# A change to a kernel

A Trainium2 kernel in raw Bass for eight cores. Each change is traced through the code before it is run; then its result is given, and at the end why.

## The inputs

From the reference program:

~~~python
D_MODEL = 2048
BATCH = 8
SEQ = 2048
DEPTH = 1
CHUNK = 64
SUB_CHUNK = 16
N_SUB = CHUNK // SUB_CHUNK
A_HEADS = 8
A_HEAD_DIM = 128
A_WIDTH = A_HEADS * A_HEAD_DIM
B_HEADS = 4
B_KEY_DIM = 128
B_VAL_DIM = 256
B_KEY_WIDTH = B_HEADS * B_KEY_DIM
B_VAL_WIDTH = B_HEADS * B_VAL_DIM
GK_RANK = 16
GATE_LOGIT_NORMALIZER = 16.0
IN_WIDTH = 4 * A_WIDTH + 2 * B_KEY_WIDTH + 2 * B_VAL_WIDTH + GK_RANK + 2 * D_MODEL
FFN_HIDDEN = -(-(8 * D_MODEL) // (3 * 256)) * 256
N_MOD = 6
EPS = 1e-6
kernel_name = "hgrn2_gla_parallel_hybrid_adaln"
def setup_inputs(seed: int = 0) -> dict:
    key = jax.random.key(seed)
    ks = jax.random.split(key, 20)
    D, L = D_MODEL, DEPTH
    def nrm(k, shape, s):
        return jax.random.normal(k, shape, jnp.float32) * s
    return {
        "x": nrm(ks[0], (BATCH, SEQ, D), 1.0),
        "c": nrm(ks[1], (BATCH, D), 1.0),
        "w_ada": nrm(ks[2], (L, D, N_MOD * D), 0.5 * D ** -0.5),
        "b_ada": nrm(ks[3], (L, N_MOD * D), 0.01),
        "norm1_w": 1.0 + nrm(ks[4], (L, D), 0.02),
        "w_in": nrm(ks[5], (L, D, IN_WIDTH), D ** -0.5),
        "w_gk2": nrm(ks[6], (L, GK_RANK, B_KEY_WIDTH), GK_RANK ** -0.5),
        "b_gk2": nrm(ks[7], (L, B_KEY_WIDTH), 0.01),
        "lb_param": nrm(ks[8], (L + 1, A_WIDTH), 0.5),
        "a_norm_w": 1.0 + nrm(ks[9], (L, A_HEAD_DIM), 0.02),
        "b_norm_w": 1.0 + nrm(ks[10], (L, B_VAL_DIM), 0.02),
        "w_up_a": nrm(ks[11], (L, A_WIDTH, D), A_WIDTH ** -0.5),
        "w_up_b": nrm(ks[12], (L, B_VAL_WIDTH, D), B_VAL_WIDTH ** -0.5),
        "w_o": nrm(ks[13], (L, D, D), D ** -0.5),
        "norm2_w": 1.0 + nrm(ks[14], (L, D), 0.02),
        "w_ffn_in": nrm(ks[15], (L, D, 2 * FFN_HIDDEN), D ** -0.5),
        "w_ffn_out": nrm(ks[16], (L, FFN_HIDDEN, D), FFN_HIDDEN ** -0.5),
        "final_norm_w": 1.0 + nrm(ks[17], (D,), 0.02),
    }
~~~

## The kernel

This version passes the check below. Parts that the changes do not touch are left out, as marked.

~~~python
import numpy as np
import concourse.bass as bass
import concourse.mybir as mybir
from concourse.bass_utils import run_bass_kernel_spmd
from contextlib import ExitStack
F32 = mybir.dt.float32
BF16 = mybir.dt.bfloat16
AF = mybir.ActivationFunctionType
ALU = mybir.AluOpType
D = 2048
T = 2048
ST = 1024
NST = T // ST
EPS = 1e-6
UNIT = 512
KB = 1024
NSLOT = 6
GK = 4
MPLAIN = 2
SM_BADA = 0
SM_N1 = 96
SM_N2 = 112
SM_NF = 128
SM_LB0 = 144
SM_LB1 = 152
SM_ANW = 160
SM_BNW = 161
SM_BGK = 163
SM_C = 167
SM_LO = 183
NSM = 184
TABLE = {AF.Tanh: 'S', AF.Silu: 'S', AF.Ln: 'L', AF.Exp: 'L'}
class Tl:
    def __init__(self, base, name, off, ncols, dtype, parts=128, p0=0, keys=None, gran=0):
        self.base, self.name, self.off, self.ncols, self.dtype = base, name, off, ncols, dtype
        self.parts, self.p0, self.fixed, self.gran = parts, p0, keys, gran
        self.esz = 2 if dtype == BF16 else 4
        size = ncols * self.esz
        if name == 'PS':
            ap = base[p0:p0 + parts, :]
            if dtype == BF16:
                ap = ap.bitcast(BF16)
            self.ap = ap[:, off // self.esz:off // self.esz + ncols]
            self.keys = keys
            return
        ap = base[p0:p0 + parts, off // 4:(off + size + 3) // 4]
        if dtype == BF16:
            ap = ap.bitcast(BF16)
        self.ap = ap
        unit = gran or UNIT
        self.keys = keys or tuple((name, unit, u) for u in range(off // unit, (off + size - 1) // unit + 1))
    def cols(self, lo, hi, p0=None, parts=None):
        return Tl(self.base, self.name, self.off + lo * self.esz, hi - lo, self.dtype,
                  self.parts if parts is None else parts, self.p0 if p0 is None else p0, self.fixed, self.gran)
class Key:
    def __init__(self, ap, keys):
        self.ap, self.keys = ap, keys
# ... lines 58 to 60 left out
LAT = {'pe': 0.21, 'act': 0.12, 'dve': 0.10, 'pool': 0.15}
class Graph:
    def __init__(self, nc, es):
        self.nc, self.es = nc, es
        self.eng = {'pe': nc.tensor, 'act': nc.scalar, 'dve': nc.vector, 'pool': nc.gpsimd, 'sp': nc.sync}
        self.ops = []
        self.lastw = {}
        self.readers = {}
        self.K = 0.0
        self.nsem = 0
    def newsem(self, name):
        self.nsem += 1
        return self.es.enter_context(self.nc.semaphore(f"{name}_{self.nsem}"))
    def op(self, eng, fns, reads=(), writes=(), cost=0.2, key=0.0, dsem=None, nbytes=0, table=None, after=(), lag=0.0):
        o = Op()
        o.lag = lag
        o.idx = len(self.ops)
        o.eng, o.cost, o.dsem, o.nbytes, o.table = eng, cost, dsem, nbytes, table
        o.fns = fns if isinstance(fns, (list, tuple)) else [fns]
        o.key = self.K + key + 1e-6 * o.idx
        preds = {}
        for t in reads:
            for k in t.keys:
                w = self.lastw.get(k)
                if w is not None:
                    preds[w] = 2
                if k[0] == 'PS':
                    for r in self.readers.get(k, ()):
                        if self.ops[r].eng != eng:
                            preds.setdefault(r, 1)
        for t in writes:
            for k in t.keys:
                w = self.lastw.get(k)
                if w is not None:
                    preds.setdefault(w, 1)
                for r in self.readers.get(k, ()):
                    preds.setdefault(r, 1)
        for a in after:
            preds.setdefault(a.idx, 1)
        preds.pop(o.idx, None)
        for t in reads:
            for k in t.keys:
                self.readers.setdefault(k, []).append(o.idx)
        for t in writes:
            for k in t.keys:
                self.lastw[k] = o.idx
                self.readers[k] = []
        o.preds = preds
        self.ops.append(o)
        return o
# ... lines 111 to 216 left out
def build_nc(trace=None):
    nc = bass.Bass("TRN2", target_bir_lowering=False)
    def din(name, shape):
        return nc.dram_tensor(name, list(shape), F32, kind="ExternalInput").ap()
# ... lines 221 to 227 left out
    w_ada_d = din("w_ada_l", [64, 128, 2048])
    w_in_d = din("w_in_l", [56, 128, 2048])
# ... lines 230 to 237 left out
    outT = nc.dram_tensor("outT", [16, 128, T], F32, kind="ExternalOutput").ap()
    with ExitStack() as es:
        g = Graph(nc, es)
        SBb = es.enter_context(nc.sbuf_tensor("SB", [128, 207 * KB // 4], F32))
        PSb = [es.enter_context(nc.psum_tensor(f"PS{i}", [128, 512], F32)) for i in range(8)]
        def sb(off, n, dt, parts=128):
            return Tl(SBb, 'SB', off, n, dt, parts)
        def bank(i, dt=F32):
            return Tl(PSb[i], 'PS', 0, 512 if dt == F32 else 1024, dt, keys=(('PS', i),))
        o = 0
        def const(n, dt, gran=0):
            nonlocal o
            t = Tl(SBb, 'SB', o, n, dt, gran=gran)
            if gran:
                t = Tl(SBb, 'SB', o, n, dt, keys=None, gran=gran)
            o += (n * t.esz + 63) // 64 * 64
            return t
# ... lines 255 to 279 left out
        WOF = 16 * KB
        HT = 44 * KB
        MG = 76 * KB
        Y = 108 * KB
        Z = 140 * KB
        def ring(off, n, cols, dt):
            esz = 2 if dt == BF16 else 4
            tiles = [sb(off + i * cols * esz, cols, dt) for i in range(n)]
            st = [0]
            def nxt():
                st[0] += 1
                return tiles[(st[0] - 1) % n]
            return nxt
        hT = [sb(HT + 2 * KB * k, 1024, BF16) for k in range(16)]
# ... lines 294 to 321 left out
        def dbank():
            dpos[0] += 1
            return dring[(dpos[0] - 1) % len(dring)]
        def sbank():
            spos[0] += 1
            return 4 + (spos[0] - 1) % 4
        wsem = [g.newsem("w") for _ in range(NSLOT)]
        wpos = [0]
        def isap(x):
            return isinstance(x, Tl)
        def act(out, in_, func, bias=None, scale=None, key=0.0):
            kw = {}
            if bias is not None:
                kw['bias'] = bias.ap if isap(bias) else bias
            if scale is not None:
                kw['scale'] = scale.ap if isap(scale) else scale
            aps = [x for x in (bias, scale) if isap(x)]
            n = in_.ncols
            cost = 0.19 + n * 0.000833 + 0.09 * len(aps)
            return g.op('act', lambda e: e.activation(out=out.ap, in_=in_.ap, func=func, **kw), reads=[in_] + aps,
                 writes=[out], cost=cost, key=key, table=TABLE.get(func))
        def tt(out, in0, in1, op, key=0.0, in1ap=None, outap=None, in0ap=None):
            return g.op('dve', lambda e: e.tensor_tensor(out=outap if outap is not None else out.ap,
                                                  in0=in0ap if in0ap is not None else in0.ap,
                                                  in1=in1ap if in1ap is not None else in1.ap, op=op),
                 reads=[in0, in1], writes=[out], cost=0.155 + in0.ncols * 0.00104, key=key)
        def padd(out, in0, in1, key=0.0):
            g.op('pool', lambda e: e.tensor_tensor(out=out.ap, in0=in0.ap, in1=in1.ap, op=ALU.add),
                 reads=[in0, in1], writes=[out], cost=0.3 + in0.ncols * 0.0027, key=key)
        def ts(out, in0, s1, s2, op0, op1, key=0.0):
            aps = [x for x in (s1, s2) if isap(x)]
            v1 = s1.ap if isap(s1) else s1
            v2 = s2.ap if isap(s2) else s2
            g.op('dve', lambda e: e.tensor_scalar(out=out.ap, in0=in0.ap, scalar1=v1, scalar2=v2, op0=op0, op1=op1),
                 reads=[in0] + aps, writes=[out], cost=0.16 + in0.ncols * 0.00052 + 0.05 * len(aps), key=key)
        def stt(out, in0, s, in1, op0, op1, key=0.0, accum=None):
            aps = [s] if isap(s) else []
            v = s.ap if isap(s) else s
            kw = {'accum_out': accum.ap} if accum is not None else {}
            return g.op('dve', lambda e: e.scalar_tensor_tensor(out=out.ap, in0=in0.ap, scalar=v, in1=in1.ap, op0=op0, op1=op1, **kw),
                 reads=[in0, in1] + aps, writes=[out] + ([accum] if accum is not None else []),
                 cost=0.2 + in0.ncols * 0.00104 + (0.1 if accum is not None else 0), key=key)
        def copy(out, in_, key=0.0, eng='dve', outap=None, inap=None, n=None):
            n = in_.ncols if n is None else n
            if eng == 'dve':
                f = 0.00052 if in_.name == 'SB' else 0.00104
                g.op('dve', lambda e: e.tensor_copy(out=outap if outap is not None else out.ap,
                                                    in_=inap if inap is not None else in_.ap),
                     reads=[in_], writes=[out], cost=0.155 + n * f, key=key)
            else:
                act(out, in_, AF.Copy, key=key)
        def dma(q, out, in_, sem, reads=(), writes=(), nbytes=0, key=0.0, after=(), lag=0.0):
            oa = out.ap if hasattr(out, 'keys') else out
            ia = in_.ap if hasattr(in_, 'keys') else in_
            return g.op(q, lambda e: e.dma_start(out=oa, in_=ia), reads=list(reads), writes=list(writes), dsem=sem,
                        nbytes=nbytes, cost=0.6, key=key, after=after, lag=lag)
        def memset(t, v):
            g.op('dve', lambda e: e.memset(t.ap, v), writes=[t], cost=0.1 + t.ncols * 0.001)
        def mm(fns, reads, writes, cost, key=0.0):
            g.op('pe', fns, reads=reads, writes=writes, cost=cost, key=key)
        hold = []
        def wload(src, ncols, key=0.0, after=(), lag=0.0):
            i = wpos[0] % NSLOT
            wpos[0] += 1
            t = sb(WOF + i * 4096, ncols, BF16)
            full = sb(WOF + i * 4096, 2048, BF16)
            dma('pool', t, src, wsem[i], writes=[full], nbytes=128 * ncols * 4, key=key - 20.0, after=list(after) + hold, lag=lag)
            return t
        def wpair(t, src, sem, key=0.0):
            dma('pool', t, src, sem, writes=[t], nbytes=512 * t.ncols, key=key - 20.0)
            return t
        def wload2(src, key=0.0, ncols=4096):
            wpos[0] += wpos[0] % 2
            i = wpos[0] % NSLOT
            wpos[0] += 2
            return wpair(sb(WOF + i * 4096, ncols, BF16), src, wsem[i], key)
        def H(t, hf):
            if isinstance(hf, tuple):
                return t.cols(hf[0], hf[0] + hf[1])
            return t.cols(hf * 512, hf * 512 + 512)
        def width(hf):
            return hf[1] if isinstance(hf, tuple) else 512
        def dense_half(w, acts, hf, evac, gk=GK):
            nk = len(acts)
            n = width(hf)
            p = bank(dbank()).cols(0, n)
            for k0 in range(0, nk, gk):
                ks = range(k0, min(nk, k0 + gk))
                fns = [(lambda e, k=k: e.matmul(p.ap, w.ap[:, k * 128:(k + 1) * 128], H(acts[k], hf).ap,
                                                start=(k == 0), stop=(k == nk - 1))) for k in ks]
                mm(fns, [w] + [H(acts[k], hf) for k in ks], [p], 0.000421 * n * len(ks))
                g.K += 0.000421 * n * len(ks)
            evac(hf, p)
        def product(p, w, acts, first, again=False):
            nk = len(acts)
            for k0 in range(0, nk, GK):
                ks = range(k0, min(nk, k0 + GK))
                fns = [(lambda e, k=k: e.matmul(p.ap, w.ap[:, k * 128:(k + 1) * 128], acts[k].ap,
                                                start=(first and k == 0), stop=(k == nk - 1),
                                                skip_group_check=again)) for k in ks]
                mm(fns, [w] + [acts[k] for k in ks], [p], 0.2154 * len(ks))
                g.K += 0.2154 * len(ks)
        def vtt(out, in0, in1, op, reads, writes, n, key=0.0):
            g.op('dve', lambda e: e.tensor_tensor(out=out, in0=in0, in1=in1, op=op), reads=reads, writes=writes,
                 cost=0.16 + n * 0.00052, key=key)
# ... lines 427 to 463 left out
        def rr(t, c):
            return t.ap.rearrange("p (n t) -> p n t", t=c)
# ... lines 466 to 480 left out
            def again():
                for i in range(hk):
                    mid = ev[i].cols(512, 1536)
                    s_ = sums[i].ap.rearrange("p (n c) -> p n c", n=1).broadcast_to([128, 2, 512])
                    vtt(rr(both[i], 512), rr(mid, 512), s_, ALU.add, [mid, sums[i]], [both[i]], 1024, key=-8.0)
            return bs, make, again
        def tt16(out, in0, in1, op, n):
            vtt(out.ap, in0.ap, in1.ap, op, [in0, in1], [out], n, key=-10.0)
        def dense(src, acts, evac, gk=GK, w=None):
            w = w or wload(src, len(acts) * 128)
            for hf in range(2):
                dense_half(w, acts, hf, evac, gk)
# ... lines 493 to 497 left out
        usem = [g.newsem("u") for _ in range(4)]
# ... lines 499 to 513 left out
        for t_ in persA + persB:
            memset(t_, 0.0)
        for t_, c_ in ((cm64, 64), (cm128, 128)):
            memset(t_, 1.0)
            g.op('dve', lambda e, t_=t_, c_=c_: e.memset(t_.ap.rearrange("p (n c) -> p n c", c=c_)[:, :, 0:1], 0.0),
                 writes=[t_], cost=0.1)
        def sm(c0, n=1):
            return smalls.cols(c0, c0 + n)
        tt(lbt, sm(SM_LB0, 8), sm(SM_LB1, 8), ALU.subtract)
        act(lbt, lbt, AF.Tanh, scale=0.5)
        ts(alpha, lbt, 0.25, 0.75, ALU.mult, ALU.add)
# ... lines 525 to 527 left out
        ts(bsc1, sm(SM_BADA + 16, 16), 1.0, None, ALU.add, ALU.bypass)
        def col(t, i):
            return t.cols(i, i + 1)
        def ada_chunk(m, w, key):
            stt(w, w, 1.0, cond, ALU.mult, ALU.mult, accum=col(modr, m), key=key)
        def norm_finish(acc, rs, hf):
            accs = acc if isinstance(acc, list) else [acc]
            p = bank(sbank()).cols(0, width(hf))
            mm([lambda e, n=n, a=a: e.matmul(p.ap, onesD.ap, H(a, hf).ap, start=(n == 0), stop=(n == len(accs) - 1))
                for n, a in enumerate(accs)], [onesD] + [H(a, hf) for a in accs], [p], 0.0018 * width(hf) * len(accs))
            act(H(rs, hf), p, AF.Ln, bias=EPS)
            act(H(rs, hf), H(rs, hf), AF.Exp, scale=-0.5)
        def phaseA_first():
            adar = ring(172 * KB, 8, 2048, BF16)
            asem = [g.newsem("a") for _ in range(8)]
            xall = [sb(Y + 4 * KB * k, 1024, F32) for k in range(16)]
            rs = sb(MG, 1024, F32)
            r_q = ring(MG + 4 * KB, 4, 1024, F32)
            nb = [bank(0), bank(1)]
            xl = [dma('sp', xall[k], xT[k, :, 0:ST], xsem[k], writes=[xall[k]], nbytes=1 << 19, key=-500) for k in range(16)]
            for k in range(16):
                q = r_q()
                act(q, xall[k], AF.Square, key=-300)
                for hf in range(2):
                    mm([lambda e, k=k, hf=hf, q=q: e.matmul(nb[hf].ap, onesD.ap, H(q, hf).ap, start=(k == 0), stop=(k == 15))],
                       [onesD, H(q, hf)], [nb[hf]], 0.87, key=-300)
            for hf in range(2):
                act(H(rs, hf), nb[hf], AF.Ln, bias=EPS, key=-300)
                act(H(rs, hf), H(rs, hf), AF.Exp, scale=-0.5, key=-300)
            ccol = sb(MG + 20 * KB, 16, BF16)
            act(ccol, sm(SM_C, 16), AF.Silu, key=-800)
            ws = []
            banks = [[bank(2 * j + hf) for hf in range(2)] for j in range(3)]
            hts = []
            gate = {1: 8, 2: 11}
            for kc in range(16):
                for i in range(2):
                    m = 16 * (1 - i) + kc
                    n = 2 * kc + i
                    w = adar()
                    dma('pool', w, w_adc_d[m], asem[n % 8], writes=[w], nbytes=1 << 20, key=-400 + n,
                        after=[xl[gate.get(n, 13)]] if 0 < n < 8 else ())
                    if n % 2 and n < 6:
                        ws.append(wload(w_in_d[(8, 0, 24)[n // 2]], 2048, key=-380 + n + 0.5, after=[xl[13]]))
                    p = bank(6 + i)
                    mm([lambda e, p=p, w=w, k=k: e.matmul(p.ap[:, 0:1], w.ap[:, k * 128:(k + 1) * 128], ccol.ap[:, k:k + 1],
                                                          start=(k == 0), stop=(k == 15)) for k in range(16)],
                       [w, ccol], [p], 1.0, key=-400)
                    if i == 0:
                        ts(col(a1, kc), p.cols(0, 1), col(bsc1, kc), sm(SM_N1 + kc), ALU.add, ALU.mult, key=-400)
                    else:
                        tt(col(mod, m), p.cols(0, 1), sm(SM_BADA + m), ALU.add, key=-400)
                for hf in range(2):
                    x = H(xall[kc], hf)
                    tt(x, x, H(rs, hf), ALU.mult, key=-350)
                for hf in range(2):
                    hts.append(act(H(hT[kc], hf), H(xall[kc], hf), AF.Identity, bias=col(mod, kc), scale=col(a1, kc), key=-350))
            for kc in range(16):
                for j in range(3):
                    for hf in range(2):
                        p = banks[j][hf]
                        mm([lambda e, p=p, j=j, hf=hf, kc=kc: e.matmul(p.ap, ws[j].ap[:, kc * 128:(kc + 1) * 128],
                                                                       H(hT[kc], hf).ap, start=(kc == 0), stop=(kc == 15))],
                           [ws[j], H(hT[kc], hf)], [p], 0.2154, key=-100)
            return banks, hts
        def next_squares(s, step):
            k, c = step // 4, step % 4
            x = sb((206, 15)[c % 2] * KB, 256, F32)
            rs = sb(40 * KB, 1024, F32)
            acc = rs.cols(c * 256, c * 256 + 256)
            dma('sp', x, xT[k, :, s * ST + c * 256:s * ST + c * 256 + 256], nsem[c % 2], writes=[x], nbytes=1 << 17, lag=4.0)
            if k:
                act(x, x, AF.Square, key=8)
                tt(acc, acc, x, ALU.add, key=8)
            else:
                act(acc, x, AF.Square, key=8)
            if k == 15 and c % 2:
                norm_finish(rs, rs, c // 2)
        def next_hidden(s, k):
            rs = sb(40 * KB, 1024, F32)
            n = k % 5
            x = sb((188 + 4 * n) * KB if n < 2 else MG + 4 * n * KB, 1024, F32)
            dma('sp', x, xT[k, :, s * ST:s * ST + ST], psem[1 + n], writes=[x], nbytes=1 << 19)
            for hf in range(2):
                tt(H(x, hf), H(x, hf), H(rs, hf), ALU.mult, key=8)
            for hf in range(2):
                act(H(hT[k], hf), H(x, hf), AF.Identity, bias=col(mod, k), scale=col(a1, k), key=8)
        class Hd:
            pass
        def scan(dst, src, mask):
            g.op('dve', lambda e: e.tensor_tensor_scan(out=dst.ap, data0=mask.ap, data1=src.ap, initial=0.0,
                                                       op0=ALU.mult, op1=ALU.add),
                 reads=[mask, src], writes=[dst], cost=1.22)
        def kdec(h, hf, eb, C):
            n = 512 // C
            b0, b1 = H(h.B0, hf), H(h.B1, hf)
            tt(b1, b0, eb, ALU.mult, outap=rr(b1, C), in0ap=rr(b0, C),
               in1ap=rr(eb, C)[:, :, C - 1:C].broadcast_to([128, n, C]))
            e_ = h.ebl.cols(hf * n, hf * n + n)
            copy(e_, eb, outap=e_.ap.rearrange("p (n o) -> p n o", o=1), inap=rr(eb, C)[:, :, C - 1:C], n=n)
        hcount = [0]
        def newhead(ne):
            h = Hd()
            h.B0, h.B1, h.B2, h.B5 = r_B0(), r_B1(), r_B2(), r_B5()
            h.B4 = [r_B4() for _ in range(ne)]
            h.ebl = ebl_t[hcount[0] % 3]
            hcount[0] += 1
            return h
        def vgroup(gi):
            ws = [wload(w_v_d[gi * 4 + i], 2048) for i in range(4)]
            vt = r_v[gi % 2]
            for tb in range(8):
                p = bank(dbank())
                for i in range(4):
                    fns = [(lambda e, i=i, j=j, p=p, tb=tb: e.matmul(p.ap, hT[4 * i + j].ap[:, tb * 128:(tb + 1) * 128],
                                                         ws[i].ap[:, j * 512:(j + 1) * 512],
                                                         start=(i == 0 and j == 0), stop=(i == 3 and j == 3)))
                           for j in range(4)]
                    mm(fns, [ws[i]] + [hT[4 * i + j].cols(tb * 128, tb * 128 + 128) for j in range(4)], [p], 0.2154 * 4)
                    g.K += 0.2154 * 4
                copy(vt.cols(tb * 512, tb * 512 + 512), p)
            return vt
        def frontA(i, h, pre={}):
            ebs = {}
            def ev_f(hf, p):
                th, b, eb, enb = r_th(), r_b(), r_eb(), r_enb()
                act(th, p, AF.Tanh, scale=0.5)
                act(b, th, AF.Ln, bias=col(alpha, i), scale=col(beta, i))
                scan(b, b, cm64)
                act(eb, b, AF.Exp)
                act(enb, b, AF.Exp, scale=-1.0)
                stt(H(h.B0, hf), th, 1.0, enb, ALU.subtract, ALU.mult)
                kdec(h, hf, eb, 64)
                ebs[hf] = eb
            def ev_q(hf, p):
                q = r_sq()
                act(q, p, AF.Silu)
                stt(H(h.B2, hf), q, col(nbeta, i), ebs[hf], ALU.mult, ALU.mult)
            def ev_g(hf, p):
                act(H(h.B4[0], hf), p, AF.Silu)
            for n_, c_, ev in (('f', 8 + i, ev_f), ('q', i, ev_q), ('g', 24 + i, ev_g)):
                if n_ in pre:
                    for hf in range(2):
                        ev(hf, pre[n_][hf])
                else:
                    dense(w_in_d[c_], hT, ev)
        def gk_low(after):
            dma('sp', wgk2, wgk2_d[:, :], csem[7], writes=[wgk2], nbytes=1 << 18, key=-30, after=after)
            dma('pool', wgkl, wgkl_d[:, :], csem[8], writes=[wgkl], nbytes=1 << 18, key=-30, after=after)
            copy(wg_hi, wgk2)
            tt(wg_lo, wgk2, wg_hi, ALU.subtract)
            for hf in range(2):
                p = bank(dbank())
                fns = [(lambda e, k=k, p=p, hf=hf: e.matmul(p.ap[32 * (k % 4):32 * (k % 4) + 32, :], wgkl.ap[:, k * 32:(k + 1) * 32],
                                                H(hT[k], hf).ap, start=(k < 4), stop=(k >= 12),
                                                tile_position=(0, 32 * (k % 4)))) for k in range(16)]
                mm(fns, [wgkl] + [H(t, hf) for t in hT], [p], 1.0)
                copy(gkh, p)
                stt(gkl[hf], gkh, sm(SM_LO), p, ALU.mult, ALU.add)
        def frontB(i, h):
            ebs, enbs = {}, {}
            for hf in range(2):
                p = bank(dbank())
                mm([lambda e, p=p, hf=hf, w_=w_, n_=n_: e.matmul(p.ap, w_.ap[:, i * 128:(i + 1) * 128], gkl[hf].ap,
                                                                 start=(n_ == 0), stop=(n_ == 1))
                    for n_, w_ in enumerate((wg_hi, wg_lo))], [wg_hi, wg_lo, gkl[hf]], [p], 0.43)
                b, eb, enb = r_b(), r_eb(), r_enb()
                act(b, p, AF.Exp, bias=col(nbgk, i), scale=-1.0)
                act(b, b, AF.Ln, bias=1.0)
                scan(b, b, cm128)
                act(eb, b, AF.Exp, scale=-1.0 / 16.0)
                act(enb, b, AF.Exp, scale=1.0 / 16.0)
                ebs[hf], enbs[hf] = eb, enb
            def ev_k(hf, p):
                tt(H(h.B0, hf), p, enbs[hf], ALU.mult)
                kdec(h, hf, ebs[hf], 128)
            def ev_q(hf, p):
                stt(H(h.B2, hf), p, 128.0 ** -0.5, ebs[hf], ALU.mult, ALU.mult)
            dense(w_in_d[36 + i], hT, ev_k)
            dense(w_in_d[32 + i], hT, ev_q)
            for ec in range(2):
                dense(w_in_d[48 + 2 * i + ec], hT, lambda hf, p, ec=ec: act(H(h.B4[ec], hf), p, AF.Silu))
        scount = [0, 0]
        def tail(h, C, dv, vt, vcol, pers, nw, ychunks):
            ne = dv // 128
            nch = 512 // C
            gs = 512 // dv
            ones = onesA if dv == 128 else onesB
            tb = bank(sbank(), BF16)
            fns = [(lambda e, b=b: e.transpose(tb.ap[:, b * 128:(b + 1) * 128], h.B1.ap[:, b * 128:(b + 1) * 128], ident.ap))
                   for b in range(8)]
            mm(fns, [h.B1, ident], [tb], 0.5)
            copy(h.B5, tb, eng='act')
            def stile(c):
                return r_S[(scount[0] + c // gs) % 3].cols((c % gs) * dv, (c % gs) * dv + dv)
            def sbf(c):
                return r_Sbf[(scount[1] + c // gs) % 4].cols((c % gs) * dv, (c % gs) * dv + dv)
            N = 2 * nch
            copy(stile(0), pers)
            for hf in range(2):
                sc = bank(sbank())
                fns = [(lambda e, j=j, b=4 * hf + j, sc=sc: e.matmul(
                    sc.ap[:, j * 128:(j + 1) * 128], h.B0.ap[:, b * 128:(b + 1) * 128],
                    h.B2.ap[:, b * 128:(b + 1) * 128], start=True, stop=True)) for j in range(4)]
                mm(fns, [H(h.B0, hf), H(h.B2, hf)], [sc], 0.25)
                B7 = r_B7()
                mk = m64 if C == 64 else m128
# ... lines 735 to 757 left out
                for ec in range(ne):
# ... lines 759 to 761 left out
                    for j in range(4):
# ... lines 763 to 767 left out
                        for cc in range(128 // C):
                            c = (128 // C) * b + cc
                            fns.append(lambda e, j=j, b=b, cc=cc, p=p, sb_=sbf(c).ap[:, ec * 128:ec * 128 + 128]: e.matmul(
                                p.ap[:, j * 128 + cc * C:j * 128 + cc * C + C], sb_,
                                h.B2.ap[:, b * 128 + cc * C:b * 128 + cc * C + C], start=False, stop=(cc == 128 // C - 1)))
                    mm(fns, [B7, H(h.B2, hf)] + [vt.cols((4 * hf + j) * 512 + vcol, (4 * hf + j) * 512 + vcol + dv) for j in range(4)]
                       + [sbf(nch * hf + k) for k in range(nch)], [p], 0.5)
                nb = bank(sbank())
                qs = []
                for ec in range(ne):
                    q = r_B8()
                    act(q, ob[ec], AF.Square)
                    qs.append(q)
                fns = [(lambda e, ec=ec, nb=nb, qs=qs: e.matmul(nb.ap, ones.ap, qs[ec].ap, start=(ec == 0), stop=(ec == ne - 1)))
                       for ec in range(ne)]
                mm(fns, [ones] + qs, [nb], 0.2154 * ne)
                rs = r_rs()
                act(rs, nb, AF.Ln, bias=EPS)
                act(rs, rs, AF.Exp, scale=-0.5)
                for ec in range(ne):
                    t_ = tt_tiles[ec]
                    stt(t_, ob[ec], sm(nw + ec), rs, ALU.mult, ALU.mult)
                    tt(H(ychunks[ec], hf), t_, H(h.B4[ec], hf), ALU.mult)
            scount[0] += N // gs
            scount[1] += N // gs
        ada_todo = []
        def ada_some(n):
            for _ in range(n):
                if ada_todo:
                    m = ada_todo.pop(0)
                    ada_chunk(m, wload(w_ada_d[m - 32], 2048, lag=5.0), 0.0)
                    blk = m // 16
                    tt(col(mod, m), col(modr, m), sm(SM_BADA + m), ALU.add, key=4.0)
                    if blk == 2:
                        ts(col(gt1h, m - 32), col(mod, m), 0.5, None, ALU.mult, ALU.bypass, key=4.0)
                    if blk == 4:
                        ts(col(a2, m - 64), col(mod, m), 1.0, sm(SM_N2 + m - 64), ALU.add, ALU.mult, key=4.0)
        banks, hts = phaseA_first()
        dma('pool', cst, cst_d[:, :], csem[2], writes=[cst], nbytes=384 * 512, after=hts[20:21])
        hold[:] = hts[26:27]
        ada_todo += list(range(32, 48)) + list(range(64, 80)) + list(range(48, 64)) + list(range(80, 96))
        for s in range(NST):
            tok0 = s * ST
            hs = {}
            vt = None
            for i in range(8):
                if i not in hs:
                    hs[i] = newhead(1)
                    if s == 0 and i == 0:
                        frontA(0, hs[0], {'f': banks[0], 'q': banks[1], 'g': banks[2]})
                        hs[1] = newhead(1)
                        frontA(1, hs[1])
                        hold[:] = []
                    else:
                        frontA(i, hs[i])
                if i % 4 == 0:
                    vt = vgroup(i // 4)
                tail(hs[i], 64, 128, vt, (i % 4) * 128, persA[i], SM_ANW, [yT[i]])
                if s == 0 and i > 1:
                    ada_some(2)
            gk_low(hts[31:] if s == 0 else ())
            for i in range(4):
                h = newhead(2)
                if i % 2 == 0:
                    vt = vgroup(2 + i // 2)
                frontB(i, h)
                tail(h, 128, 256, vt, (i % 2) * 256, persB[i], SM_BNW, [yT[8 + 2 * i], yT[9 + 2 * i]])
                if s == 0:
                    ada_some(3)
            c_tha = ring(172 * KB, 2, 512, F32)
            c_thb = ring(176 * KB, 4, 512, F32)
            c_a = ring(184 * KB, 4, 512, F32)
            c_b = ring(192 * KB, 2, 512, F32)
            c_s = ring(196 * KB, 4, 1024, BF16)
            cst = {}
            m_new = [sb(Z + KB * i, 512, BF16) for i in range(24)]
            m_rights, m_sums, _ = right_sides(hT, m_new[:8], [m_new[8 + 2 * i:10 + 2 * i] for i in range(8)])
            def upload(i, fc, src):
                if fc < MPLAIN:
                    return None
                n = 2 * i + fc % 2
                t = sb(Z + (24 + 2 * n) * KB, 1024, BF16)
                dma('pool', t, src[fc], usem[n], writes=[t], nbytes=1 << 19, key=-20.0)
                return t
            def merge_a(fc):
# ... lines 853 to 855 left out
                def ev_ua(hf, p):
                    pa[hf] = c_a()
                    stt(pa[hf], tha[hf], 1.0, p, ALU.add, ALU.mult)
                def ev_m(c11, c12, c21, c22):
                    tha[0], tha[1], thb[0], thb[1] = c11, c_tha(), c_thb(), c22
                    act(tha[1], c12, AF.Tanh, scale=0.5)
                    act(thb[0], c21, AF.Tanh, scale=0.5)
                    act(c11, c11, AF.Tanh, scale=0.5)
                    act(c22, c22, AF.Tanh, scale=0.5)
                if fc < MPLAIN:
                    for hf in range(2):
                        tha[hf] = c_tha()
                        act(tha[hf], plain(wp, 0, hT, hf), AF.Tanh, scale=0.5)
                    for hf in range(2):
                        thb[hf] = c_thb()
                        act(thb[hf], plain(wp, 1, hT, hf), AF.Tanh, scale=0.5)
                else:
                    if fc == MPLAIN:
                        dring[:] = list(range(8))
                    strassen(wp, 8, m_rights, c_s, c_tha, ev_m, c_thb)
                dense(w_upa_d[fc], yT[0:8], ev_ua, w=upload(0, fc, w_upa_d))
                if fc == MPLAIN - 1:
                    m_sums()
                if s == 0:
                    ada_some(2)
            mops = {}
            def merge_b(fc):
                thb, pa = cst[fc]
                def ev_ub(hf, p):
                    b_ = c_b()
                    stt(b_, thb[hf], 1.0, p, ALU.add, ALU.mult)
                    mops[fc] = tt(H(mg[fc], hf), pa[hf], b_, ALU.add)
                dense(w_upb_d[fc], yT[8:16], ev_ub, w=upload(1, fc, w_upb_d))
            merge_a(0)
            for fc in range(16):
                if fc + 1 < 16:
# ... lines 892 to 898 left out
            def xload(fc):
                dma('sp', xres[fc], xT[fc, :, tok0:tok0 + ST], xsem[fc], writes=[xres[fc]], nbytes=1 << 19, key=-40,
                    after=[mops[4 + fc]] if 5 < fc < 8 else ())
            def proj(fc, hfs, w):
                def ev(hf, p):
                    x = H(xres[fc], hf)
                    stt(x, p, col(gt1h, fc), x, ALU.mult, ALU.add)
                    q = d_q() if fc else H(accD, hf)
                    act(q, x, AF.Square)
                    if fc:
                        tt(H(accD, hf), H(accD, hf), q, ALU.add)
                for hf in hfs:
                    dense_half(w, mg, hf, ev)
            def h2half(hf):
                norm_finish(accD, rsD, hf)
                for fc in range(16):
                    t_ = d_t()
                    tt(t_, H(xres[fc], hf), H(rsD, hf), ALU.mult)
                    act(H(mg[fc], hf), t_, AF.Identity, bias=col(mod, 48 + fc), scale=col(a2, fc))
            for fc in range(16):
                xload(fc)
            for fc in range(10):
                proj(fc, (0, 1), wload(w_o_d[fc], 2048))
            def wextra(i, src):
                t = sb(HT + (24 + 4 * i) * KB, 2048, BF16)
                dma('pool', t, src, psem[6 + i], writes=[t], nbytes=1 << 20, key=-20.0)
                return t
            ws = [wextra(i, w_o_d[10 + i]) for i in range(2)] + [wload(w_o_d[fc], 2048) for fc in range(12, 16)]
            for hf in range(2):
                for i in range(6):
                    proj(10 + i, (hf,), ws[i])
                h2half(hf)
            dring[:] = [0, 1, 2, 3, 4, 5]
            dpos[0] = 0
            spos[0] = 2
            actT = [sb(172 * KB + 2 * KB * j, 1024, BF16) for j in range(12)]
# ... lines 935 to 937 left out
            rights, right_sums, right_again = right_sides(mg, t_new[:8], [t_new[8 + 2 * i:10 + 2 * i] for i in range(8)])
            acc3 = sb(MG + 22 * KB, 1024, F32)
            acc4 = sb(MG, 1024, F32)
            rs3 = sb(MG + 26 * KB, 1024, F32)
            q3 = ring(196 * KB, 4, 512, F32)
            nexta = [0]
            def hidden(j, hf, wp):
                sg = r_t()
                act(sg, plain(wp, 0, mg, hf), AF.Silu)
                tt(H(actT[j], hf), plain(wp, 1, mg, hf), sg, ALU.mult)
            def hidden2(j, wp):
                def evac(c11, c12, c21, c22):
                    sg = r_t()
                    act(sg, c12, AF.Silu)
                    act(c11, c11, AF.Silu)
                    tt(H(actT[j], 0), c21, c11, ALU.mult)
                    tt(H(actT[j], 1), c22, sg, ALU.mult)
                strassen(wp, 8, rights, r_s, r_t, evac)
            def ffn_out(q, fc, hfs, w):
                def ev(hf, p):
                    x = H(xres[fc], hf)
                    stt(x, p, col(mod, 80 + fc), x, ALU.mult, ALU.add)
                    if q == 3 and s + 1 < NST:
                        t_ = q3() if fc else H(acc3, hf)
                        act(t_, x, AF.Square)
                        if fc:
                            tt(H(acc3, hf), H(acc3, hf), t_, ALU.add)
                    elif q == 3:
                        a_ = H((acc3, acc4)[fc % 2], hf)
                        t_ = q3().cols(0, width(hf)) if fc > 1 else a_
                        act(t_, x, AF.Square)
                        act(x, x, AF.Copy, scale=sm(SM_NF + fc), key=2.5)
                        if fc > 1:
                            (padd if fc % 2 else lambda o_, a, b: tt(o_, a, b, ALU.add))(a_, a_, t_)
# ... lines 972 to 975 left out
            def act_sums(i):
                e0, e1, o0, o1 = [H(t, hf) for t in actT[2 * i:2 * i + 2] for hf in range(2)]
                for out, p_, q_ in ((e1, e1, e0), (a_t2[i], o1, e1), (a_t3[i], a_t2[i], e0), (a_t4[i], o0, a_t2[i])):
                    vtt(out.ap, p_.ap, q_.ap, ALU.subtract, [p_, q_], [out], 512)
# ... lines 980 to 991 left out
                def add(x, p, gt):
                    stt(x, p, gt, x, ALU.mult, ALU.add)
# ... lines 994 to 1007 left out
            def final(hf, late):
# ... lines 1009 to 1018 left out
                for f0 in ((4, 12, 0, 8) if n == 512 else (12, 0, 4, 8)):
# ... lines 1020 to 1023 left out
                    g.op('pool' if pl else 'dve',
                         lambda e, base=base, rsb=rsb: e.tensor_tensor(out=base, in0=base, in1=rsb, op=ALU.mult),
                         reads=xs + [H(rs3, hf)], writes=xs, cost=0.155 + 4 * n * (0.0027 if pl else 0.00104), key=late)
                    dma('sp', outT[f0:f0 + 4, :, tok0 + c0:tok0 + c0 + n].rearrange("f p t -> p f t"), base,
                        osm[f0], reads=xs, nbytes=512 * n * 4, key=late)
            for q in range(4):
                nj = 12 if q < 3 else 8
                if q == 3 and s + 1 == NST:
                    wq = []
                    for i, off in enumerate((40, 42, 188, 190, 192, 194, 204)):
                        wq.append(sb(off * KB, 1024, BF16))
                        dma('pool', wq[i], w_fo_d[i], qsem[i], writes=[wq[i]], nbytes=1 << 19, key=10.0 * i)
                if q:
                    right_again()
                for j in range(nj):
                    hc = q * 12 + j
                    if q == 0 and j == 0:
                        wps = [wload2(w_fi_d[0])]
                        wps.append(wpair(sb(HT + 24 * KB, 4096, BF16), w_fi_d[1], psem[6]))
                        wps.append(wload2(w_fi_d[2]))
                        for hf in range(2):
                            for i in range(3):
                                hidden(i, hf, wps[i])
                        right_sums()
                    elif q > 0 or j > 2:
                        hidden2(j, wload2(w_fi_d[hc]))
                    if s == 0 and q == 0:
                        ada_some(2 if j in (1, 4, 6, 8) else 0)
                    if s + 1 < NST and q > 0:
                        for _ in range(3 if q == 2 else 2):
                            if nexta[0] < 64:
                                next_squares(s + 1, nexta[0])
                                nexta[0] += 1
                if q < 3:
                    for i in range(6):
                        act_sums(i)
                    for i in range(8):
                        ffn_out2(i, wload2(w_fp_d[q, i], ncols=3072))
                elif s + 1 < NST:
                    for fc in range(10):
                        ffn_out(q, fc, (0, 1), wload(w_fo_d[fc], 1024))
                        next_hidden(s + 1, fc)
                    for fc in range(10, 16):
                        next_hidden(s + 1, fc)
                    ws = []
                    for i in range(2):
                        ws.append(sb(MG + 4 * i * KB, 1024, BF16))
                        dma('pool', ws[i], w_fo_d[10 + i], qsem[i], writes=[ws[i]], nbytes=1 << 19, key=-20.0)
                    ws += [wload(w_fo_d[fc], 1024) for fc in range(12, 16)]
                    for hf in range(2):
                        for i in range(6):
                            ffn_out(q, 10 + i, (hf,), ws[i])
                        final(hf, 2.0 + 6.0 * hf)
                else:
# ... lines 1078 to 1097 left out
def _colchunks(W):
    K, N = W.shape
    return np.ascontiguousarray(W.reshape(K // 128, 128, N // 128, 128).transpose(2, 1, 0, 3)).reshape(N // 128, 128, (K // 128) * 128)
def _blockpairs(W):
    K, N = W.shape
    A = W.reshape(K // 256, 2, 128, 2, N // 256, 128).transpose(4, 3, 1, 2, 0, 5)
    A = A.reshape(N // 256, 2, 2, 128, K // 2)
    return np.ascontiguousarray(np.stack([A[:, 1, 1], A[:, 0, 1], A[:, 1, 0], A[:, 0, 0]], axis=2)).reshape(N // 256, 128, 2 * K)
def _pcol(v):
    return np.ascontiguousarray(v.reshape(-1, 128).T)
def make_consts():
    ident = np.eye(128, dtype=np.float32)
    j = np.arange(128)[:, None]
    i = np.arange(128)[None, :]
    m64 = ((j // 64 == i // 64) & (j <= i)).astype(np.float32)
    m128 = (j <= i).astype(np.float32)
    return np.concatenate([ident, m64, m128], axis=1)
def prep_inputs(x, c, w_ada, b_ada, norm1_w, w_in, w_gk2, b_gk2, lb_param, a_norm_w, b_norm_w,
# ... lines 1116 to 1124 left out
    wgk2 = np.tile(f(w_gk2)[0], (8, 1))
# ... lines 1126 to 1167 left out
_NC_CACHE = {}
# ... lines 1169 to 1179 left out
~~~

## The check

Each version is built for the chip and then run in the instruction-level simulator with its race detector on. The run must end, and the outputs must be finite and agree with the reference within bounds. A version can fail by a data race, a semaphore race, a deadlock, NaN or inf, wrong values, a read of memory that it has not written, or a refusal by the build. The simulator fills memory that was never written with NaN and refuses most reads of bytes that still belong to an earlier tile. The race detector takes semaphore waits and drains, with what follows from them, as order. Queue order serves between TensorE's matmuls and transposes, except in the row-tile case below; on another engine it does not order a compute instruction's write after an earlier compute instruction's read, whatever the distance. It also counts as data races, when nothing orders them, two engines on one PSUM bank and 32-partition quadrant, reads included; two matmuls from different row tiles of one tiling mode into one bank and quadrant; and two Pool instructions in which different Q7 cores both read or both write the same 16 partitions, the cores being counted from each operand's start partition. A wait on an engine's compute instruction covers its earlier compute instructions. Most reads of SBUF or PSUM bytes last written under another tensor's name are refused, padding included.

## Change 1, to the kernel above

~~~diff
--- before.py
+++ after.py
@@ -17,6 +17,8 @@
 NSLOT = 6
 GK = 4
 MPLAIN = 2
+E1, E2 = 8, 13
+EARLY = ((0, 24), (1, 9), (1, 1), (2, 10), (2, 2), (3, 11), (8, 36), (9, 37), (10, 38), (11, 39))
 SM_BADA = 0
 SM_N1 = 96
 SM_N2 = 112
@@ -380,9 +382,13 @@
         def mm(fns, reads, writes, cost, key=0.0):
             g.op('pe', fns, reads=reads, writes=writes, cost=cost, key=key)
         hold = []
-        def wload(src, ncols, key=0.0, after=(), lag=0.0):
-            i = wpos[0] % NSLOT
-            wpos[0] += 1
+        nslot = [NSLOT]
+        def wload(src, ncols, key=0.0, after=(), lag=0.0, slot=None):
+            i = wpos[0] % nslot[0]
+            if slot is None:
+                wpos[0] += 1
+            else:
+                i = slot
             t = sb(WOF + i * 4096, ncols, BF16)
             full = sb(WOF + i * 4096, 2048, BF16)
             dma('pool', t, src, wsem[i], writes=[full], nbytes=128 * ncols * 4, key=key - 20.0, after=list(after) + hold, lag=lag)
@@ -537,6 +543,15 @@
                 for n, a in enumerate(accs)], [onesD] + [H(a, hf) for a in accs], [p], 0.0018 * width(hf) * len(accs))
             act(H(rs, hf), p, AF.Ln, bias=EPS)
             act(H(rs, hf), H(rs, hf), AF.Exp, scale=-0.5)
+        parts = {}
+        def dense_late(c, ev):
+            w = wload(w_in_d[c, :, E2 * 128:2048], 2048 - E2 * 128)
+            def add(hf, p):
+                part = H(parts[c], hf)
+                tt(part, p, part, ALU.add)
+                ev(hf, part)
+            for hf in range(2):
+                dense_half(w, hT[E2:], hf, add)
         def phaseA_first():
             adar = ring(172 * KB, 8, 2048, BF16)
             asem = [g.newsem("a") for _ in range(8)]
@@ -557,9 +572,49 @@
             ccol = sb(MG + 20 * KB, 16, BF16)
             act(ccol, sm(SM_C, 16), AF.Silu, key=-800)
             ws = []
-            banks = [[bank(2 * j + hf) for hf in range(2)] for j in range(3)]
+            banks = [[bank(2 * j + hf) for hf in range(2)] for j in range(2)]
             hts = []
             gate = {1: 8, 2: 11}
+            half = [sb(WOF + 8 * KB + 2 * KB * i, 1024, BF16) for i in range(8)]
+            hsem = wsem[2:6] + usem
+            ne = [0]
+            ebank = [0]
+            def early_load(i, stage, key):
+                k0, k1 = ((0, E1), (E1, E2))[stage]
+                t = half[ne[0] % 8]
+                dma('pool', t.cols(0, (k1 - k0) * 128), w_in_d[EARLY[i][1], :, k0 * 128:k1 * 128], hsem[ne[0] % 8],
+                    writes=[t], nbytes=(k1 - k0) << 16, key=key)
+                ne[0] += 1
+                return t
+            def early(i, stage, w):
+                k0, k1 = ((0, E1), (E1, E2))[stage]
+                for hf in range(2):
+                    p = bank(4 + ebank[0] % 3)
+                    ebank[0] += 1
+                    for q0 in range(k0, k1, GK):
+                        ks = range(q0, min(k1, q0 + GK))
+                        mm([lambda e, p=p, k=k: e.matmul(p.ap, w.ap[:, (k - k0) * 128:(k - k0 + 1) * 128], H(hT[k], hf).ap,
+                                                         start=(k == k0), stop=(k == k1 - 1)) for k in ks],
+                           [w] + [H(hT[k], hf) for k in ks], [p], 0.2154 * len(ks), key=-95)
+                    part = H(parts[EARLY[i][1]], hf)
+                    if stage:
+                        tt(part, p, part, ALU.add, key=-90)
+                    else:
+                        copy(part, p, key=-90)
+            for i, (h_, c_) in enumerate(EARLY):
+                parts[c_] = sb((MG + 18 * KB + 4 * KB * i) if 0 < i < 3 else Y + 4 * KB * max(0, i - 2), 1024, F32)
+            eload = {}
+            nq = [0]
+            def queue(kc):
+                m = len(EARLY)
+                n_ = {7: 2, 8: 2, 9: 2, 10: 2, 11: 2, 12: 2, 13: 2, 14: 3, 15: 3}.get(kc, 0)
+                for _ in range(n_):
+                    if nq[0] < 2 * m:
+                        st, i = nq[0] // m, nq[0] % m
+                        eload[st, i] = early_load(i, st, -400 + 2 * kc + 1.2 + 0.1 * _)
+                        early_todo.append((i, st, eload[st, i]))
+                        nq[0] += 1
+            early_todo = []
             for kc in range(16):
                 for i in range(2):
                     m = 16 * (1 - i) + kc
@@ -567,9 +622,9 @@
                     w = adar()
                     dma('pool', w, w_adc_d[m], asem[n % 8], writes=[w], nbytes=1 << 20, key=-400 + n,
                         after=[xl[gate.get(n, 13)]] if 0 < n < 8 else ())
-                    if n % 2 and n < 6:
-                        ws.append(wload(w_in_d[(8, 0, 24)[n // 2]], 2048, key=-380 + n + 0.5, after=[xl[13]]))
-                    p = bank(6 + i)
+                    if n < 2:
+                        ws.append(wload(w_in_d[(8, 0)[n]], 2048, key=-380 + 2 * n + 1.5, after=[xl[13]]))
+                    p = bank(7)
                     mm([lambda e, p=p, w=w, k=k: e.matmul(p.ap[:, 0:1], w.ap[:, k * 128:(k + 1) * 128], ccol.ap[:, k:k + 1],
                                                           start=(k == 0), stop=(k == 15)) for k in range(16)],
                        [w, ccol], [p], 1.0, key=-400)
@@ -582,13 +637,16 @@
                     tt(x, x, H(rs, hf), ALU.mult, key=-350)
                 for hf in range(2):
                     hts.append(act(H(hT[kc], hf), H(xall[kc], hf), AF.Identity, bias=col(mod, kc), scale=col(a1, kc), key=-350))
-            for kc in range(16):
-                for j in range(3):
+                for j in range(2):
                     for hf in range(2):
                         p = banks[j][hf]
                         mm([lambda e, p=p, j=j, hf=hf, kc=kc: e.matmul(p.ap, ws[j].ap[:, kc * 128:(kc + 1) * 128],
                                                                        H(hT[kc], hf).ap, start=(kc == 0), stop=(kc == 15))],
                            [ws[j], H(hT[kc], hf)], [p], 0.2154, key=-100)
+                queue(kc)
+                while early_todo and (early_todo[0][1] == 0 or kc >= E2 - 1):
+                    early(*early_todo.pop(0))
+            assert not early_todo and nq[0] == 2 * len(EARLY)
             return banks, hts
         def next_squares(s, step):
             k, c = step // 4, step % 4
@@ -669,6 +727,8 @@
                 if n_ in pre:
                     for hf in range(2):
                         ev(hf, pre[n_][hf])
+                elif c_ in parts:
+                    dense_late(c_, ev)
                 else:
                     dense(w_in_d[c_], hT, ev)
         def gk_low(after):
@@ -703,7 +763,10 @@
                 kdec(h, hf, ebs[hf], 128)
             def ev_q(hf, p):
                 stt(H(h.B2, hf), p, 128.0 ** -0.5, ebs[hf], ALU.mult, ALU.mult)
-            dense(w_in_d[36 + i], hT, ev_k)
+            if 36 + i in parts:
+                dense_late(36 + i, ev_k)
+            else:
+                dense(w_in_d[36 + i], hT, ev_k)
             dense(w_in_d[32 + i], hT, ev_q)
             for ec in range(2):
                 dense(w_in_d[48 + 2 * i + ec], hT, lambda hf, p, ec=ec: act(H(h.B4[ec], hf), p, AF.Silu))
@@ -795,7 +858,7 @@
             for _ in range(n):
                 if ada_todo:
                     m = ada_todo.pop(0)
-                    ada_chunk(m, wload(w_ada_d[m - 32], 2048, lag=5.0), 0.0)
+                    ada_chunk(m, wload(w_ada_d[m - 32], 2048, lag=5.0, slot=5 if nslot[0] == 5 else None), 0.0)
                     blk = m // 16
                     tt(col(mod, m), col(modr, m), sm(SM_BADA + m), ALU.add, key=4.0)
                     if blk == 2:
@@ -803,6 +866,7 @@
                     if blk == 4:
                         ts(col(a2, m - 64), col(mod, m), 1.0, sm(SM_N2 + m - 64), ALU.add, ALU.mult, key=4.0)
         banks, hts = phaseA_first()
+        nslot[0] = 5
         dma('pool', cst, cst_d[:, :], csem[2], writes=[cst], nbytes=384 * 512, after=hts[20:21])
         hold[:] = hts[26:27]
         ada_todo += list(range(32, 48)) + list(range(64, 80)) + list(range(48, 64)) + list(range(80, 96))
@@ -814,7 +878,7 @@
                 if i not in hs:
                     hs[i] = newhead(1)
                     if s == 0 and i == 0:
-                        frontA(0, hs[0], {'f': banks[0], 'q': banks[1], 'g': banks[2]})
+                        frontA(0, hs[0], {'f': banks[0], 'q': banks[1]})
                         hs[1] = newhead(1)
                         frontA(1, hs[1])
                         hold[:] = []
@@ -823,8 +887,8 @@
                 if i % 4 == 0:
                     vt = vgroup(i // 4)
                 tail(hs[i], 64, 128, vt, (i % 4) * 128, persA[i], SM_ANW, [yT[i]])
-                if s == 0 and i > 1:
-                    ada_some(2)
+                if s == 0:
+                    ada_some((0, 0, 0, 1, 2, 2, 2, 2)[i])
             gk_low(hts[31:] if s == 0 else ())
             for i in range(4):
                 h = newhead(2)
@@ -833,7 +897,9 @@
                 frontB(i, h)
                 tail(h, 128, 256, vt, (i % 2) * 256, persB[i], SM_BNW, [yT[8 + 2 * i], yT[9 + 2 * i]])
                 if s == 0:
-                    ada_some(3)
+                    ada_some((4, 4, 3, 0)[i])
+            parts.clear()
+            nslot[0] = NSLOT
             c_tha = ring(172 * KB, 2, 512, F32)
             c_thb = ring(176 * KB, 4, 512, F32)
             c_a = ring(184 * KB, 4, 512, F32)
@@ -876,7 +942,7 @@
                 dense(w_upa_d[fc], yT[0:8], ev_ua, w=upload(0, fc, w_upa_d))
                 if fc == MPLAIN - 1:
                     m_sums()
-                if s == 0:
+                if s == 0 and fc > 0:
                     ada_some(2)
             mops = {}
             def merge_b(fc):
@@ -919,6 +985,8 @@
                 xload(fc)
             for fc in range(10):
                 proj(fc, (0, 1), wload(w_o_d[fc], 2048))
+                if s == 0 and 5 < fc:
+                    ada_some(1)
             def wextra(i, src):
                 t = sb(HT + (24 + 4 * i) * KB, 2048, BF16)
                 dma('pool', t, src, psem[6 + i], writes=[t], nbytes=1 << 20, key=-20.0)
@@ -1048,7 +1116,7 @@
                     elif q > 0 or j > 2:
                         hidden2(j, wload2(w_fi_d[hc]))
                     if s == 0 and q == 0:
-                        ada_some(2 if j in (1, 4, 6, 8) else 0)
+                        ada_some(2 if j in (3, 5, 7, 8, 9) else 0)
                     if s + 1 < NST and q > 0:
                         for _ in range(3 if q == 2 else 2):
                             if nexta[0] < 64:
~~~

### Trace

1. The diff in order:
- E1, E2 and EARLY: ten chunks of `w_in`, each computed in two k stages.
- `wload`: modulus `nslot[0]`, optional fixed `slot`.
- `parts` and `dense_late`: k 13..15 added to stored partial sums.
- `phaseA_first`: two pre-accumulated products (banks 0..3), early products in banks 4..6, ada columns in bank 7. Half tiles lie at WOF+8K..24K on `wsem[2:6] + usem`.
- The kc loops are merged and `queue` is added.
- `frontA` and `frontB` use `dense_late`. The ada loads get slot 5 and a new spread.
- `nslot` is 5 for the heads of s=0 and 6 afterwards.

2. Does the early queue drain? `n_` is 2 for kc 7..13 (14 loads) and 3 for kc 14 and 15 (6 more), 20 in all, which equals 2*10. Stage 0 reads hT[0..7], all recorded by kc=7. Stage 1 reads hT[8..12] and is popped only when `kc >= E2 - 1`, which is 12. The final assert holds.

3. Shapes. Stage 0 loads 8*128 = 1024 columns into a 1024-column half tile. Stage 1 loads 640 and indexes `(k - k0)*128`, up to 640. `dense_late` loads 2048-1664 = 384 columns and `hT[13:]` has 3 entries. Each group has a start at its first k and a stop at its last. The k ranges 0..7, 8..12 and 13..15 cover the contraction exactly once, with fp32 partials.

4. Partial-sum storage. Entry 0 (chunk 24) is at Y. Entries 1 and 2 (chunks 9, 1) are at MG+22K and MG+26K. Entries 3..9 are at Y+4K..Y+32K. Do they overwrite live x tiles? `xall[k]` is Y+4K*k, so the Y entries take xall[0..7]. Those were turned into hT before `queue(7)`, and their readers are in the graph under the same 'SB' keys. In MG, `rs`, `r_q` and `ccol` end just past MG+20K, so 22K..30K is free in phase A. The placement of `yT` and of the head rings is in omitted lines and is not guessed at. Every part is written by `copy` before `tt(part, p, part)` reads it.

5. Operands. `tt(part, p, part)` has one PSUM input and one SBUF input, and its output is fp32 in SBUF. The Trainium skill's PSUM page allows VectorE at most one tensor input from PSUM, so this is legal. The callbacks `ev_f`, `ev_q`, `ev_g` and `ev_k` receive an SBUF fp32 tile, which ScalarE and VectorE may read.

6. PSUM banks. The norm uses banks 0 and 1 and finishes before hT, since hT depends on `rs`. Products use 0..3, early ones 4, 5, 6 in rotation, ada columns 7. Could one group's start clear another's bits? No: each bank holds one group at a time. `banks[j][hf]` stays open across kc, but nothing else writes banks 0..3 in that time. Reuse of 4..7 carries ('PS', i) dependencies.

7. Ada count. A heads give 1+2+2+2+2 = 9, B heads 4+4+3 = 11, total 20, above the 16 that `gt1h` needs. Merge adds 15*2, giving 50; `h2half` needs 48. Proj fc 6..9 adds 4, giving 54. FFN j 3, 5, 7, 8, 9 adds 10, giving 64. All are present before `ffn_out2` of q=0.

8. Slots against half tiles. half[i] starts at WOF+8K+2K*i. Slot 2 holds half[0,1], slot 3 half[2,3], slot 4 half[4,5], slot 5 half[6,7]. The semaphores are half[0] wsem[2], half[1] wsem[3], half[2] wsem[4], half[3] wsem[5], half[4..7] usem[0..3]. Byte reuse is guarded, because `wload` writes `full`, whose keys cover both halves.

9. Is semaphore reuse guarded too? In the earlier kernel `wsem[i]` always went with the bytes at slot i, so the byte dependency ordered its successive loads behind the readers. Now wsem[4] serves half[2], which is in slot 3, and also slot 4's `wload`. `op` adds no dependency for an equal `dsem`. The last loads per half are ne=16..19 for half[0..3] and ne=12..15 for half[4..7].

10. First wloads after phase A, with wpos=2: chunk 24 takes slot 2, chunk 9 slot 3, chunk 1 slot 4. The load of chunk 1 has as printed predecessors `hold`, hts[26] (hT[13], half 0), and the readers of ne=12 and ne=13. Nothing names the reader of ne=18, the last half[2] load, also on wsem[4]. PE reads ne=12 and 13 well before ne=18.

11. Do earlier queue entries supply the order? The slot 2 load waits for the readers of ne=16 and 17, the slot 3 load for those of ne=18 and 19. If both precede slot 4's load on the Pool queue, the order exists. Their keys are about -20, -18.7 and -17.4. Slot 4's load becomes ready first, however. `schedule` is not printed. The old `hold` list, which keeps later loads back until hts[26], suggests that ready loads are otherwise issued at once.

12. Timing by keys: ne=13 is at about -372.7, then ada loads 28 to 31 and ne=14..17, then ne=18 at about -368.7. Roughly 5.6 MB lies between the landings of ne=13 and ne=18, about 15 us. Slot 4's load can therefore be issued while ne=18 is in flight or unread. Both then add 16 to wsem[4]. The Trainium skill's DMA page warns that two DMAs in flight on one semaphore can fill each other's count, so a wait for ne=18 could pass on increments of chunk 1's load.

13. The other reuses. wsem[2] stays inside its slot. wsem[3]: slot 3's load waits for the PE reader of ne=19, and PE's reader of ne=17 comes earlier in key order, so it closes if that order holds. wsem[5] serves half[3], which is in slot 3, and also slot 5: the first slot 5 use is at head i=3, but its load waits only for the readers of half[6] and half[7], and nothing names the reader of ne=19. usem is reused in the merge, far behind. wsem[4] and wsem[5] stay open.

14. Weighing. Arithmetic, counts, banks and byte hazards close. The weak places are wsem[4], shared by half[2] and slot 4, and wsem[5], shared by half[3] and slot 5, with no edge between the two users of either. A guard in the unprinted emitter, or a Pool order that keeps slots 2 and 3 ahead, would save them. On the printed lines the forecast is a semaphore race, with a pass quite possible.

Verdict before the run: it fails with a semaphore race (chance of passing: 45 in 100).

### Result

The version failed with a data race.

~~~text
RaceCondition: Single-core race (core 0)
READ(SB) without proper synchronization with prior op WRITE(SB) which is Activation instruction #34, but this READ is only synchronized with Activation instructions through #33.
Prior Instruction I-493 : ACT Activation out=[dt.bfloat16@SB_set+26112:[[105984, 128], [1, 512]]] in=[dt.float32@SB_set+31232:[[52992, 128], [1, 512]], dt.float32@SB_set+3299:[[52992, 128], [1, 1]], dt.float32@SB_set+3395:[[52992, 128], [1, 1]], 0] func=ActivationFunctionType.Identity  update:S[e_act_99]++1
Current Instruction I-505 :  PE Matmult out=[dt.float32@PS4_set:[[512, 128], [1, 512]]] in=[dt.bfloat16@SB_set+26112:[[105984, 128], [1, 512]], dt.bfloat16@SB_set+12672:[[105984, 128], [1, 128]]] start_tensor_calc=False stop_tensor_calc=False tile_size=(128, 128) tile_position=(0, 0)  update:S[e_pe_98]++1
~~~

## Trying a fix

The PE read starts at element 26112 of bf16, byte 52224, which is 51 KB: half 1 of hT[3]. Its weight, element 12672, is byte 25344, or WOF + 8 KB + 768: half[0] at k=3. PS4 is the bank of the first early product, whose hf is 0. In `early` the lambda binds p and k but not hf, and runs at emission, after the hf loop ended at 1. Thus the hf=0 group computes half 1 while its read list names half 0, so it waits only through Activation #33 and not #34. The change set this off with its new lambda; it needs hf bound per iteration. Step 12's hazard on wsem[4] also stands: half[2] lies in slot 3. Pairing each wsem with a half of its own slot gives the byte dependency that orders reuse.

~~~diff
--- before.py
+++ after.py
@@ -577,5 +577,5 @@
             gate = {1: 8, 2: 11}
             half = [sb(WOF + 8 * KB + 2 * KB * i, 1024, BF16) for i in range(8)]
-            hsem = wsem[2:6] + usem
+            hsem = [wsem[2], usem[0], wsem[3], usem[1], wsem[4], usem[2], wsem[5], usem[3]]
             ne = [0]
             ebank = [0]
@@ -594,5 +594,5 @@
                     for q0 in range(k0, k1, GK):
                         ks = range(q0, min(k1, q0 + GK))
-                        mm([lambda e, p=p, k=k: e.matmul(p.ap, w.ap[:, (k - k0) * 128:(k - k0 + 1) * 128], H(hT[k], hf).ap,
+                        mm([lambda e, p=p, k=k, hf=hf: e.matmul(p.ap, w.ap[:, (k - k0) * 128:(k - k0 + 1) * 128], H(hT[k], hf).ap,
                                                          start=(k == k0), stop=(k == k1 - 1)) for k in ks],
                            [w] + [H(hT[k], hf) for k in ks], [p], 0.2154 * len(ks), key=-95)
~~~

With hf bound, each early product reads the half that its dependencies name, and both halves of the partial sums become right. The eight semaphores remain distinct; each later `wload` on wsem[2..5] now waits for the reader of the half that used the same semaphore. No tile moves and the number of loads does not change. Left over are the usem reuse in the merge, and the life of the partial sums in Y and MG against tiles placed in omitted lines. A pass is likely. Chance of passing: 82 in 100.

The patched version passed the check.

The run confirms that both hunks together satisfy the check; the patched version was not run on a chip. Binding `hf` cures the fault, since each pass now reads and multiplies the half it declares. The early products keep their place and no part of the change is given up. The `hsem` hunk was never tested alone, so the hazard of step 12 is neither proven nor refuted.

## Why change 1 failed

Python looks up a free variable of a lambda when the lambda is called, and `op` only stores the functions in `o.fns`, while the declared reads are evaluated at once. The lookup rule is the language's. The call of the stored functions lies in omitted lines, but the message bears out that it comes after the hf loop, since the first product into bank 4 reads half 1 of `hT[3]`. Before the change, the matmul lambdas of `phaseA_first` that use `hf` bound it with `hf=hf`.

A chip would be harmed too (not run): with any timing, the half 0 partials hold half 1's product, and an unordered read may also see stale bytes.

The trace in hindsight. Step 3 failed. It checked the index `(k - k0)*128` and claimed the k ranges cover the contraction, but never asked which `hf` the stored lambda sees. Step 14 repeats the error when it says that arithmetic and byte hazards close: the wrong half breaks the arithmetic, and its undeclared read is a byte hazard. Its forecast of a semaphore race named a different fault from the data race that the run reported. The printed code showed it: `for hf in range(2):` encloses `lambda e, p=p, k=k:`. `dense_half` is safe without `hf=hf`, since there `hf` is an argument fixed for the call.

Steps 9 to 12 found a real mismatch in `hsem = wsem[2:6] + usem`. The failing run stopped earlier and does not show whether it would race. The patched version gives wsem[2] to wsem[5] to `half[0]`, `half[2]`, `half[4]` and `half[6]`, each in the slot of its semaphore, so the mismatch is gone there. The counts in steps 2 and 7 hold on recount.

To carry over. When a change adds deferred lambdas inside a loop, find every free variable in the lambda body that is rebound before the lambda is called, and confirm that its present value is fixed, by a default argument or by the call of an enclosing function. Confirm too that the deferred accesses lie within the declared reads and writes.
